# A change to a kernel

A Trainium2 kernel in Tile. Each change is traced through the code before it is run; then its result is given, and at the end why.

## The inputs

From the reference program:

~~~python
D_MODEL = 1024
BATCH = 1
SEQ = 256
DEPTH = 1
EPS = 1e-6
GRID_W = 64
D_MIX = D_MODEL
GLA_HEADS = 4
GLA_DK = 64
GLA_DV = 128
GLA_KEY_WIDTH = GLA_HEADS * GLA_DK
GLA_WIDTH = GLA_HEADS * GLA_DV
GLA_GATE_RANK = 16
GLA_GATE_NORM = 16.0
GLA_CHUNK = 64
ATT_HEADS = 8
ATT_KV_HEADS = 2
ATT_HEAD_DIM = 64
ATT_WIDTH = ATT_HEADS * ATT_HEAD_DIM
ATT_KV_WIDTH = ATT_KV_HEADS * ATT_HEAD_DIM
Q_BLOCK = 128
ROPE_THETA = 10000.0
N_GROUPS = 8
EXPERTS_PER_GROUP = 8
N_EXPERTS = N_GROUPS * EXPERTS_PER_GROUP
TOP_K = 2
D_EXPERT = 512
MOE_BLOCK = 128
IN_SIZES = (GLA_KEY_WIDTH, GLA_KEY_WIDTH, GLA_WIDTH, GLA_WIDTH,
            GLA_GATE_RANK, GLA_GATE_RANK,
            ATT_WIDTH, ATT_KV_WIDTH, ATT_KV_WIDTH)
D_IN = 2336
N_MEM = 256
NORM_EPS = 1e-6
NEG_INF = -1e30
MIX_WIDTH = D_MODEL
MOBA_WIDTH = MIX_WIDTH // 2
RET_WIDTH = MIX_WIDTH - MOBA_WIDTH
MOBA_HEAD_DIM = 64
MOBA_HEADS = MOBA_WIDTH // MOBA_HEAD_DIM
MOBA_BLOCK = 256
MOBA_TOPK = 3
MOBA_Q_BLOCK = 32
def setup_inputs(seed=0):
    out = dict(first_inputs(seed))
    for name, value in second_inputs(seed + 1).items():
        if name != "x":
            out[name + "_2"] = value
    return out
def setup_inputs(seed=0):
    import zlib
    import numpy as np
    out = dict(_drawn_inputs(seed))
    spreads = {}
    factors = {'gla_up_fwd_bias': 2.936,
     'gla_out_gain': 3.78,
     'q_norm_gain': 2.859,
     'k_norm_gain': 2.768,
     'b_group': 4.863,
     'b_expert': 5.897,
     'att_out_gain': 4.025,
     'norm2_gain': 2.816}
    for name, (base, spread) in spreads.items():
        noise = np.random.default_rng([zlib.crc32(name.encode()), seed]).standard_normal(out[name].shape)
        drawn = base * np.exp(spread * noise) if base else spread * noise
        out[name] = __import__('jax').numpy.asarray(drawn.astype(out[name].dtype))
    for name, factor in factors.items():
        out[name] = (out[name] * factor).astype(out[name].dtype)
    return out
~~~

## The kernel

This version passes the check below. Parts that the changes do not touch are left out, as marked.

~~~python
import numpy as np
from contextlib import ExitStack
import concourse.bass as bass
import concourse.tile as tile
from concourse import mybir
F32 = mybir.dt.float32
F32R = mybir.dt.float32r
I32 = mybir.dt.int32
U32 = mybir.dt.uint32
AF = mybir.ActivationFunctionType
ALU = mybir.AluOpType
AX = mybir.AxisListType
# ... lines 13 to 18 left out
    same = (s // 64) == (t // 64)
# ... lines 20 to 34 left out
    ss = np.stack([-sin, sin], -1).reshape(256, 64)
# ... lines 36 to 69 left out
class Stream:
    def __init__(self, tc, specs, look):
        self.tc, self.nc, self.look = tc, tc.nc, look
        self.parts = None
        self.tiles, self.units, self.raws, self.out = [], [], {}, {}
        for ap, K, N, ku, plain in specs:
            for k0 in range(0, K, K if plain else ku):
                self.units.append((len(self.tiles), k0, K if plain else ku, N, plain))
            self.tiles.append((ap, K, N, ku))
        self.limit, self.stop = len(self.units), len(self.tiles)
        self.nload = self.nsplit = self.pos = 0
        self.live, self.taken = {}, None
        self.regions, self.pool, self.most = [], None, 0
        self.pieces = lambda i: 1
    def unit_of(self, tile):
        return next((i for i, u in enumerate(self.units) if u[0] == tile), len(self.units))
    def region(self, pool, blocks, until):
        t = pool.tile([128, blocks, 2048], F32, name=f"raw{len(self.regions)}")
        self.regions.append([t, [True] * blocks, until])
# ... lines 89 to 91 left out
    def place(self, t):
# ... lines 93 to 95 left out
        for r in self.regions:
            found, i = [], 0
            while t < r[2] and len(found) < runs and i + n <= len(r[1]):
                if all(r[1][i:i + n]):
                    found.append(i)
# ... lines 101 to 151 left out
    def split(self, upto, pinned=False):
        nc = self.nc
        while self.nsplit < min(upto, self.limit):
# ... lines 155 to 159 left out
            else:
                hi, lo = self.parts(self.nsplit, kn, N)
                a = nc.scalar.activation(hi, w, AF.Copy)
                b = nc.vector.tensor_tensor(out=lo, in0=w, in1=hi.bitcast(F32), op=ALU.subtract)
# ... lines 164 to 166 left out
                self.out[self.nsplit] = (hi, lo)
# ... lines 168 to 182 left out
class Kern:
# ... lines 184 to 196 left out
    def sumsq(self, pool, x, j, tag):
        ss = pool.tile([128, 1], F32, tag=tag + "ss", name=tag + "ss")
        self.nc.scalar.activation(j, x, AF.Square, accum_out=ss)
        return ss
    def square(self, ss, x, j, n, scale=1.0 / 32):
        self.nc.scalar.activation(j[:, 512 * n:512 * n + 512], x, AF.Square, scale=scale, accum_out=ss[:, n:n + 1])
# ... lines 203 to 209 left out
    def bank(self, tag="p", name="pt"):
        return self.psum.tile([128, 512], F32, tag=tag, name=name, bufs=4 if tag == "p" else 1)
    def banks(self, a, name):
        return [self.bank(f"{a}{i}", f"{name}{i}") for i in range(2)]
    def split_ps(self, hi, lo, ps):
        self.nc.scalar.activation(hi, ps, AF.Copy)
        self.nc.vector.tensor_tensor(out=lo, in0=ps, in1=hi.bitcast(F32), op=ALU.subtract)
# ... lines 217 to 223 left out
    def to_feature(self, x, dst_hi, dst_lo, tt, kmajor=False, groups=(0, 1)):
        ts = slice(tt * 128, tt * 128 + 128)
        for g in groups:
            ks = slice(4 * g, 4 * g + 4)
            self.split_ps(dst_hi[:, ks, ts], dst_lo[:, ks, ts], self.turned(x, g, kmajor))
# ... lines 229 to 233 left out
    def mm3(self, ah, al, k, hi, lo, tt, po, N, first, last):
        nc = self.nc
        kn = hi.shape[1]
        for q in range(kn):
            a_h = ah[:, k + q, tt * 128:tt * 128 + 128]
            a_l = al[:, k + q, tt * 128:tt * 128 + 128]
            for n0 in range(0, N, 512):
                o = po[n0 // 512] if isinstance(po, (list, tuple)) else po
                w = min(512, N - n0)
                h, l = hi[:, q, n0:n0 + w], lo[:, q, n0:n0 + w]
# ... lines 244 to 246 left out
    def dense(self, ah, al, kof, outs, N, first, last):
        hi, lo = self.st.next()
        for tt, po in enumerate(outs):
            self.mm3(ah, al, kof, hi, lo, tt, po, N, first, last)
# ... lines 251 to 256 left out
    def phase_a(self):
# ... lines 258 to 268 left out
        x, xn = self.h, self.xn
# ... lines 270 to 288 left out
        for i, n in enumerate(("q_norm_gain", "k_norm_gain")):
# ... lines 290 to 303 left out
        for g in range(2):
            gs = slice(4 * g, 4 * g + 4)
            for tt in range(2):
                ts = slice(tt * 128, tt * 128 + 128)
                t = T.tile([128, 4, 128], F32, tag="s2", bufs=3, name="t")
# ... lines 309 to 312 left out
        for tt in range(2):
            j = A.tile([128, 1024], F32, tag="la", name="junk")
            ss = self.sumsq(T, x[:, tt, :], j, "x")
            r.append(self.rstd(T, ss, 1, 1.0 / 1024, "x"))
            t = T.tile([128, 1], F32, tag="r8", name="r8")
            nc.vector.tensor_scalar(t, r[tt], 0.125, None, op0=ALU.mult)
            r8.append(t)
        zat = self.zat = A.tile([128, 2, 672], F32, tag="zat", name="zat")
        av = self.av = A.tile([128, 2, 128], F32, name="av")
        self.mixed = [xn[:, tt, :] for tt in range(2)]
        def proj(N, *dst):
            ps = self.banks("y", "pp")
            self.dense_in(N, (uh, ul), ps)
            for tt in range(2):
                for d, o, f, s in dst:
                    w = d.shape[-1]
                    nc.scalar.activation(d[:, tt, :], ps[tt][:, o:o + w], f, scale=s[tt])
        proj(512, (zat[:, :, 0:512], 0, AF.Copy, r))
        proj(288, (zat[:, :, 512:672], 0, AF.Copy, r), (av, 160, AF.Copy, r))
# ... lines 332 to 335 left out
        proj(512, (qk[:, :, 0:256], 0, AF.Copy, r8), (qk[:, :, 256:512], 256, AF.Copy, r))
        self.gqa(qT, kT, ag, 0)
        gv = A.tile([128, 2, 512], F32, tag="gv", name="gv")
        proj(512, (gv, 0, AF.Copy, r))
# ... lines 340 to 342 left out
        for tt in range(2):
# ... lines 344 to 349 left out
        for tt in range(2):
            self.to_feature(self.mixed[tt], mh, ml, tt, kmajor=True, groups=(1,))
        self.gla(la, qk, gv, gg, og)
        self.py = [self.banks(t, "py") for t in ("y", "g")]
# ... lines 354 to 357 left out
        for tt in range(2):
# ... lines 359 to 373 left out
    def gqa_prep(self):
# ... lines 375 to 377 left out
        for tt in range(2):
            x = zat[:, tt, 32:672]
            x3 = x.rearrange("p (h d) -> p h d", d=64)
            sq = T.tile([128, 640], F32, tag="x10", name="sq", bufs=1)
            ss = T.tile([128, 10], F32, tag="ss10", name="ss10")
            nc.scalar.activation(sq, x, AF.Square)
            nc.vector.tensor_reduce(ss, sq.rearrange("p (h d) -> p h d", d=64), AX.X, ALU.add)
            r = self.rstd(T, ss, 10, 1.0 / 64, "qk")
            xn = T.tile([128, 10, 64], F32, tag="x10", name="xn10", bufs=1)
            nc.vector.tensor_tensor(out=xn, in0=x3, in1=r[:, :, None].to_broadcast([128, 10, 64]), op=ALU.mult)
            t1 = A.tile([128, 10, 64], F32, tag="gg", name="t10")
            t2 = A.tile([128, 10, 64], F32, tag="gv", name="u10")
            for i, hs in ((0, slice(0, 8)), (1, slice(8, 10))):
                nh = hs.stop - hs.start
                nc.vector.tensor_tensor(out=t1[:, hs, :], in0=xn[:, hs, :],
                                        in1=self.cg[:, tt, i:i + 1, :].to_broadcast([128, nh, 64]), op=ALU.mult)
                for a in range(2):
                    nc.vector.tensor_tensor(out=t2[:, hs, a::2], in0=xn[:, hs, 1 - a::2],
                                            in1=self.sg[:, tt, i:i + 1, a::2].to_broadcast([128, nh, 32]), op=ALU.mult)
            nc.vector.tensor_tensor(out=t1[:, 0:8, :], in0=t1[:, 0:8, :], in1=t2[:, 0:8, :], op=ALU.add)
            kd = T.tile([128, 2, 2, 64], F32, tag="x10", name="kd", bufs=1)
# ... lines 399 to 405 left out
            nc.scalar.activation(qT[:, :, ts], ps.rearrange("p (j t) -> p j t", j=4), AF.Copy)
# ... lines 407 to 411 left out
    def gqa(self, qT, kT, ag, tt):
# ... lines 413 to 416 left out
        for pair in ((0, 2), (1, 3), (4, 6), (5, 7)):
            ps = self.bank()
            b = 64 * (pair[0] % 2)
            for i, h in enumerate(pair):
# ... lines 421 to 424 left out
            P = T.tile([128, 2, 256], F32, tag="s2", bufs=3, name="P")
            for i, h in enumerate(pair):
                nc.scalar.activation(P[:, i, :], ps[:, i * 256:i * 256 + 256], AF.Exp, bias=m[:, i:i + 1],
                                     accum_out=sums[:, h:h + 1])
# ... lines 429 to 433 left out
            PT = T.tile([128, 512], F32, tag="s2", bufs=3, name="PT")
            nc.vector.tensor_copy(PT, pt)
            for i, h in enumerate(pair):
# ... lines 437 to 442 left out
        o = T.tile([128, 8, 64], F32, tag="s2", bufs=3, name="oatt")
        nc.vector.tensor_tensor(out=o, in0=po, in1=rs[:, :, None].to_broadcast([128, 8, 64]), op=ALU.mult)
        o = o.rearrange("p h d -> p (h d)")
        sq = T.tile([128, 640], F32, tag="x10", name="sqo", bufs=1)[:, 0:512]
        ss = self.sumsq(T, o, sq, "o")
        r = self.rstd(T, ss, 1, 1.0 / 512, "o")
        nc.vector.scalar_tensor_tensor(self.mixed[tt][:, 512:1024], o, r, ag, op0=ALU.mult, op1=ALU.mult)
    def decay(self, up, zT):
        nc, c, A, T = self.nc, self.c, self.A, self.TA
        la = A.tile([128, 2, 512], F32, tag="la", name="la")
        for tt in range(2):
# ... lines 454 to 458 left out
        for tt in range(2):
            nc.tensor.matmul(ps[tt], zT[:, tt * 128:tt * 128 + 128], up, start=True, stop=True)
            nc.scalar.activation(e[:, tt, :], ps[tt], AF.Abs)
        nc.scalar.activation(e, e, AF.Exp, scale=-1.0)
        nc.scalar.activation(e, e, AF.Ln, bias=1.0)
        for tt in range(2):
            nc.vector.scalar_tensor_tensor(la[:, tt, :], ps[tt], 0.0, e[:, tt, :], op0=ALU.min, op1=ALU.subtract)
        self.dump("la", la)
        return la
    def gla(self, la, qk, gv, gg, og):
# ... lines 469 to 473 left out
        S = A.tile([128, 2, 2, 256], F32, tag="qT", name="S")
# ... lines 475 to 477 left out
        for tt in range(2):
# ... lines 479 to 481 left out
            nc.scalar.activation(k3[:, tt, :], o3[:, 0:256], AF.Exp, scale=1.0 / 16)
# ... lines 483 to 491 left out
        for tt in range(2):
# ... lines 493 to 495 left out
            for j in range(2):
# ... lines 497 to 503 left out
                nc.scalar.activation(E[:, j, 0:256], pd[:, 0:256], AF.Exp, scale=1.0 / 16)
                nc.scalar.activation(E[:, j, 256:384], pd[:, 384:512], AF.Exp, scale=1.0 / 16)
                nc.scalar.activation(E[:, j, 384:512], pd[:, 0:128], AF.Exp, scale=-1.0 / 16)
                nc.scalar.activation(E[:, j, 512:640], pd[:, 384:512], AF.Exp, scale=-1.0 / 16)
                nc.scalar.activation(E[:, j, 640:768], pd[:, 256:384], AF.Exp, scale=1.0 / 16)
                nc.scalar.activation(q3[:, tt, j, :], o3, AF.Exp, scale=1.0 / 16)
            ps = self.bank()
            for i in range(4):
                nc.tensor.transpose(ps[:, i * 128:i * 128 + 128], qk[:, tt, i * 128:i * 128 + 128], c("ident"))
            for j in range(2):
                for o, col in ((0, j), (384, 2 + j)):
                    ev = E[:, j, o:o + 384].rearrange("p (n t) -> p n t", n=3)
                    nc.vector.tensor_tensor(out=ev, in0=ev,
                                            in1=ps[:, None, col * 128:col * 128 + 128].to_broadcast([128, 3, 128]),
                                            op=ALU.mult)
                nc.vector.tensor_tensor(out=q3[:, tt, j, :], in0=q3[:, tt, j, :], in1=ps[:, j * 128:j * 128 + 128],
                                        op=ALU.mult)
            W = T.tile([128, 512], F32, tag="s2", bufs=3, name="W")
            for par in range(2):
                b = slice(64 * par, 64 * par + 64)
                p1, p2 = self.bank(), self.bank()
                for j in range(2):
                    for d, (ko, qo) in enumerate(((384, 0), (512, 256))):
                        nc.tensor.matmul(p1[:, (2 * d + j) * 128:(2 * d + j) * 128 + 128], E[b, j, ko:ko + 128],
                                         E[b, j, qo:qo + 128], start=True, stop=True, skip_group_check=True)
                    nc.tensor.matmul(p2[:, j * 128:j * 128 + 128], E[b, j, 640:768], E[b, j, 128:256],
                                     start=True, stop=True, skip_group_check=True)
                avw = AB[:, 0, :].rearrange("p (j a t) -> p j a t", j=2, a=2)[:, :, par, :]
                bv = AB[:, 1, :].rearrange("p (j a t) -> p j a t", j=2, a=2)[:, :, par, :]
                p1v = p1.rearrange("p (d j t) -> p d j t", d=2, j=2)
                p2v = p2[:, 0:256].rearrange("p (j t) -> p j t", j=2)
                nc.vector.copy_predicated(avw, mf, p1v[:, 0])
                nc.vector.copy_predicated(bv, mb, p1v[:, 1])
                nc.scalar.activation(avw[0:64, :, 64:128], p2v[0:64, :, 64:128], AF.Copy)
                nc.scalar.activation(avw[64:128, :, 0:64], p2v[64:128, :, 0:64], AF.Copy)
                nc.vector.tensor_tensor(out=W.rearrange("p (j a t) -> p j a t", j=2, a=2)[:, :, par, :], in0=avw, in1=bv,
                                        op=ALU.add)
            po = self.bank()
            for j in range(2):
                nc.tensor.matmul(po[:, 256 * j:256 * j + 256], q3[:, tt, j, :], S[:, tt, j, :],
                                 start=(j == 0), stop=False, skip_group_check=True)
            for h in range(4):
                hs = slice(128 * h, 128 * h + 128)
                nc.tensor.matmul(po[:, hs], W[:, hs], gv[:, tt, hs], start=False, stop=(h == 3), skip_group_check=True)
            o = self.mixed[tt][:, 0:512]
            o4 = o.rearrange("p (h e) -> p h e", h=4)
            sq = T.tile([128, 640], F32, tag="x10", name="sqg", bufs=1)[:, 0:512]
            nc.scalar.activation(sq, po, AF.Square)
            ss = T.tile([128, 4], F32, tag="ss4", name="ss4")
            nc.vector.tensor_tensor(out=o, in0=gg[:, tt, :], in1=po, op=ALU.mult)
            nc.vector.tensor_reduce(ss, sq.rearrange("p (h e) -> p h e", h=4), AX.X, ALU.add)
            r = self.rstd(T, ss, 4, 1.0 / 128, "g4")
            nc.vector.tensor_tensor(out=o4, in0=o4, in1=r[:, :, None].to_broadcast([128, 4, 128]), op=ALU.mult)
    def by_tile(self, acts, outs):
        n = len(acts)
        units = [self.st.next(n - 1 - i) for i in range(n)]
        for tt, po in enumerate(outs):
            for b in range(2):
                self.by_bank(acts, units, tt, b, po[b])
    def by_bank(self, acts, units, tt, b, po):
        nc, n = self.nc, len(acts)
        ts, bs = slice(tt * 128, tt * 128 + 128), slice(512 * b, 512 * b + 512)
        for i, ((ah, al, k), (hi, lo)) in enumerate(zip(acts, units)):
            a_h, a_l, h, l = ah[:, k, ts], al[:, k, ts], hi[:, 0, bs], lo[:, 0, bs]
            nc.tensor.matmul(po, a_h, h, start=False, stop=False)
            nc.tensor.matmul(po, a_h, l, start=False, stop=False)
            nc.tensor.matmul(po, a_l, h, start=False, stop=(i == n - 1))
    def phase_r(self):
        nc, io, c, st, Ap = self.nc, self.io, self.c, self.st, self.Ap
        h, xn, g2 = self.h, self.xn, self.g2
        M = self.M = self.pool("M", 2, "right")
        E1 = self.E1 = self.pool("E1", 1, "right")
        mh, ml, py = self.mh, self.ml, self.py
        wr = M.tile([128, 8, 72], F32, name="wr", bufs=1)
        rb = M.tile([128, 72], F32, name="rb", bufs=1)
        self.row(rb[:, 0:8], io["b_group"][0], nc.gpsimd)
        self.row(rb[:, 8:72], io["b_expert"][0], nc.gpsimd)
        nc.gpsimd.dma_start(wr[:, :, 0:8], io["w_group"][0].rearrange("(k p) g -> p k g", k=8))
        nc.gpsimd.dma_start(wr[:, :, 8:72], io["w_expert"][0].rearrange("(k p) g -> p k g", k=8))
        ss = [M.tile([128, 2], F32, name=f"ss{tt}", bufs=1) for tt in range(2)]
        acts = [(mh, ml, i) for i in range(4)]
        units = []
        st.split(self.marks[0] - 1)
        xT = M.tile([128, 8, 256], F32, tag="xs", name="xT")
        j = M.tile([128, 2, 1024], F32, tag="xs", name="junk2")
        def kt(name, *shape, dt=F32):
            return M.tile([128, 2] + list(shape), dt, name=name, bufs=1)
        lg, v, pen = kt("lg", 72), kt("v", 64), kt("pen", 8)
        mg, me, fg, fe = (kt(n, 8) for n in ("mg", "me", "fg", "fe"))
        ig, ie = (kt(n, 8, dt=U32) for n in ("ig", "ie"))
        o1, o2, sel, key, g64 = self.o1, self.o2, self.sel, self.key, self.g64 = [
            kt(n, 64) for n in ("o1", "o2", "sel", "key", "g64")]
        eg = kt("eg", 8)
        gs, d = kt("gs"), kt("d")
        p1, p2 = self.p1, self.p2 = kt("p1"), kt("p2")
        gl = lg[:, :, 0:8]
        slots = c("slots")
        pl, pc = self.banks("y", "pl"), self.bank()
        tt_, stt, ts_ = nc.vector.tensor_tensor, nc.vector.scalar_tensor_tensor, nc.vector.tensor_scalar
        rr = []
        def halves(n):
            return slice(512 * n, 512 * n + 512)
        def added(tt, n):
            tt_(out=h[:, tt, halves(n)], in0=py[tt][n], in1=h[:, tt, halves(n)], op=ALU.add)
            tt_(out=xn[:, tt, halves(n)], in0=h[:, tt, halves(n)], in1=g2[:, halves(n)], op=ALU.mult)
            self.square(ss[tt], h[:, tt, halves(n)], j[:, tt], n)
        def turned(tt, n):
            nc.scalar.activation(xT[:, 4 * n:4 * n + 4, tt * 128:tt * 128 + 128], self.turned(xn[:, tt], n), AF.Copy)
        def logits(tt, n):
            for k in range(4 * n, 4 * n + 4):
                nc.tensor.matmul(pl[tt][:, 0:72], xT[:, k, tt * 128:tt * 128 + 128], wr[:, k, :],
                                 start=(k == 0), stop=(k == 7), skip_group_check=True)
# ... lines 616 to 632 stand in the diff
        def best(x, m, i, f):
            nc.vector.max(out=m, in_=x)
            nc.vector.max_index(out=i, in_max=m, in_values=x)
            nc.vector.tensor_copy(f, i)
        def grouped(tt):
            best(gl[:, tt], mg[:, tt], ig[:, tt], fg[:, tt])
        def chosen(tt):
            ts_(pen[:, tt], slots[:, 0:8], fg[:, tt, 0:1], -1e30, op0=ALU.not_equal, op1=ALU.mult)
            tt_(out=v[:, tt].rearrange("p (g e) -> p g e", g=8), in0=lg[:, tt, 8:72].rearrange("p (g e) -> p g e", g=8),
                in1=pen[:, tt, :, None].to_broadcast([128, 8, 8]), op=ALU.add)
            best(v[:, tt], me[:, tt], ie[:, tt], fe[:, tt])
            ts_(o1[:, tt], slots[:, 0:64], fe[:, tt, 0:1], None, op0=ALU.is_equal)
            stt(sel[:, tt], slots[:, 0:64], fe[:, tt, 1:2], o1[:, tt], op0=ALU.is_equal, op1=ALU.add)
        bf = c("before")
        S0 = M.tile([128, 2, 256], F32R, tag="S", name="S0", bufs=1)
        self.S0 = S0.bitcast(F32)
        pg = self.pg = [b.rearrange("p (k s) -> p k s", k=2) for b in self.banks("g", "pg") + [self.bank(), self.bank()]]
        def ranked(tt):
            o = pc[:, 64 * tt:64 * tt + 64]
            nc.tensor.matmul(o, bf[:, 0:128], sel[:, tt], start=True, stop=(tt == 0), skip_group_check=True)
            if tt:
                nc.tensor.matmul(o, bf[:, 128:256], sel[:, 0], start=False, stop=True, skip_group_check=True)
        def placed(tt):
            stt(key[:, tt], pc[:, 64 * tt:64 * tt + 64], 1.0, sel[:, tt], op0=ALU.add, op1=ALU.mult)
            self.onehot(0, S0, (tt,))
        with self.tc.manual_schedule():
            for tt in range(2):
                self.to_feature(self.mixed[tt], mh, ml, tt, kmajor=True, groups=(0,))
            units += [st.next(3 - i) for i in range(4)]
            st.limit = self.marks[1]
            st.region(E1, 2, self.until(FALLBACK_AT + 1))
            st.fill()
            self.by_bank(acts, units, 0, 0, py[0][0])
            self.by_bank(acts, units, 0, 1, py[0][1])
            added(0, 0)
            added(0, 1)
            self.by_bank(acts, units, 1, 0, py[1][0])
            turned(0, 0)
            added(1, 0)
# ... lines 672 to 679 stand in the diff
            self.e2 = st.regions[-1][0]
            st.fill()
            logits(0, 0)
            turned(1, 0)
# ... lines 684 to 692 stand in the diff
            ranked(0)
            scaled(1)
# ... lines 695 to 706 stand in the diff
                                 skip_group_check=True)
            nc.vector.tensor_reduce(d[:, 0:1], pc[:, 128:192], AX.X, ALU.max)
            nc.vector.tensor_copy(self.maxcount, d[:, 0:1])
        def gates():
            tt_(out=eg, in0=gl, in1=mg[:, :, 0:1].to_broadcast([128, 2, 8]), op=ALU.subtract)
            tt_(out=d, in0=me[:, :, 1], in1=me[:, :, 0], op=ALU.subtract)
            nc.scalar.activation(eg, eg, AF.Exp)
            nc.scalar.activation(d, d, AF.Exp)
            nc.vector.tensor_reduce(gs, eg, AX.X, ALU.add)
            stt(p1, d, 1.0, gs, op0=ALU.add, op1=ALU.mult)
            nc.vector.reciprocal(p1, p1)
            tt_(out=p2, in0=d, in1=p1, op=ALU.mult)
            tt_(out=o2, in0=sel, in1=o1, op=ALU.subtract)
            tt_(out=g64, in0=o1, in1=p1[:, :, None].to_broadcast([128, 2, 64]), op=ALU.mult)
            tt_(out=v, in0=o2, in1=p2[:, :, None].to_broadcast([128, 2, 64]), op=ALU.mult)
            tt_(out=g64, in0=g64, in1=v, op=ALU.add)
        self.keys = keys
        self.gates = gates
    def until(self, e):
        return self.first_tile + self.tile_of[e]
    def onehot(self, g, S, tts=(0, 1)):
        for tt in tts:
            self.nc.vector.tensor_tensor(out=S[:, tt].rearrange("p (e s) -> p e s", e=8),
                                         in0=self.c("slots")[:, None, 1:33].to_broadcast([128, 8, 32]),
                                         in1=self.key[:, tt, 8 * g:8 * g + 8, None].to_broadcast([128, 8, 32]),
                                         op=ALU.is_equal)
    def gathered(self, S, pg, tt, ks=range(8)):
        for k in ks:
            b = pg[k // 2 % len(pg)]
            self.nc.tensor.matmul(b[:, k % 2, :], self.xn[:, tt, k::8], S[:, tt], start=(tt == 0 and k % 2 == 0),
                                  stop=(tt == 1), skip_group_check=True)
    def evacuated(self, xs, pg, k0):
        for i, p in enumerate(pg):
            o = xs[:, k0 + 2 * i:k0 + 2 * i + 2]
            if i % 2:
                self.nc.vector.tensor_copy(o, p)
            else:
                self.nc.scalar.activation(o, p, AF.Copy)
    def up_gate(self, xs, w, bank="p"):
        r, (a, b) = w
        lo, d = min(a, b), abs(a - b)
        ps = self.bank(bank)
        for k in range(8):
            for j in range(4):
                self.nc.tensor.matmul(ps[32 * j:32 * j + 32, 0:256], xs[:, k, :],
                                      self.pair(r, lo, d, 512 * k + 128 * j, 128), start=(k == 0), stop=(k == 7),
                                      skip_group_check=True)
        g, u = ps[:, 0:128], ps[:, 128:256]
        return (g, u) if a < b else (u, g)
    def pair(self, r, lo, d, o, n):
        i = o // 2048
        return r[:, lo + i:lo + i + d + 1:d, o % 2048:o % 2048 + n]
    def gated(self, g, u):
        nc, M = self.nc, self.M
        sg = M.tile([128, 128], F32, tag="sg", name="sg")
        hp = M.tile([128, 4, 32], F32, tag="hp", name="hp")
        hT = M.tile([128, 4, 32], F32, tag="hT", name="hT")
        nc.scalar.activation(sg, g, AF.Silu)
        nc.vector.tensor_tensor(out=hp.rearrange("p m q -> p q m"), in0=u.rearrange("p (q m) -> p q m", m=4),
                                in1=sg.rearrange("p (q m) -> p q m", m=4), op=ALU.mult)
        nc.vector.transpose(hT.rearrange("p m s -> p (m s)"), hp.rearrange("p m q -> p (m q)"))
        return hT
    def down(self, hT, r, ys, e, bank="p"):
        nc = self.nc
        py = self.bank(bank)
        for m in range(4):
            for q in range(4):
                nc.tensor.matmul(py[32 * q:32 * q + 32, 0:256], hT[:, m, :], r[:, m, 256 * q:256 * q + 256],
                                 start=(m == 0), stop=(m == 3), skip_group_check=True)
        o = slice(32 * (e % 4), 32 * (e % 4) + 32)
        for q in range(4):
            nc.vector.tensor_copy(ys[o, 256 * q:256 * q + 256], py[32 * q:32 * q + 32, 0:256])
    def turned_back(self, Sg, b):
        nc = self.nc
        ST = self.M.tile([128, 256], F32, tag="ST", name="ST")
        pt = self.bank()
        for tt in range(2):
            nc.tensor.transpose(pt[:, tt * 128:tt * 128 + 128], Sg[:, tt, 128 * b:128 * b + 128], self.c("ident"))
        nc.vector.tensor_copy(ST, pt[:, 0:256])
        return ST
    def scatter(self, ys, ST):
        nc, h = self.nc, self.h
        for tt in range(2):
            pa = self.banks("y", "pa")
            for n in range(2):
                ns = slice(512 * n, 512 * n + 512)
                nc.tensor.matmul(pa[n], ST[:, tt * 128:tt * 128 + 128], ys[:, ns], start=True, stop=True)
                o = h[:, tt, ns]
                nc.vector.tensor_tensor(out=o, in0=pa[n], in1=o, op=ALU.add)
    def experts(self):
        nc, M, st = self.nc, self.M, self.st
        def new(tag, *shape, bufs=2):
            return M.tile([128] + list(shape), F32, tag=tag, name=tag, bufs=bufs)
        xs = new("xs", 8, 256)
        self.evacuated(xs, self.pg, 0)
        S, Sg, nxt, ys, wait = self.S0, None, None, None, []
        for e in range(64):
            g, i = divmod(e, 8)
            if i == 0 and e:
                xs, nxt = nxt, None
            if i % 4 == 0:
                ys = new("ys", 1024)
            gu = self.up_gate(xs[:, :, 32 * i:32 * i + 32], st.next(), "y0" if e == 63 else "p")
# ... lines 810 to 817 left out
            if i == 1:
                Sg = new("Sg", 2, 256, bufs=1)
                nc.vector.tensor_tensor(out=Sg.rearrange("p t (e s) -> p t e s", e=8),
# ... lines 821 to 823 left out
            if i in (2, 6):
                ST = self.turned_back(Sg, i // 4)
            if g < 7:
                if i == 3:
                    S = new("S", 2, 256, bufs=1)
                    self.onehot(g + 1, S)
                if i in (5, 6):
                    if i == 5:
                        nxt = new("xs", 8, 256)
                    ks = range(4 * (i - 5), 4 * (i - 5) + 4)
                    pg = [b.rearrange("p (k s) -> p k s", k=2) for b in self.banks("g", "pg")]
                    for tt in range(2):
                        self.gathered(S, pg, tt, ks)
                    self.evacuated(nxt, pg, ks[0])
# ... lines 838 to 848 left out
            if e == 63:
                return self.last_expert(hT, ys, ST)
            self.down(hT, st.next(), ys, e)
            st.release()
            if i % 4 == 3:
                wait.append((ys, ST))
# ... lines 855 to 864 left out
    def last_gains(self):
        nc, io = self.nc, self.io
        self.row(self.xn[:, 0, :], io["final_gain"], nc.gpsimd)
        g = self.M.tile([8, 2, 128], F32, tag="S", name="g", bufs=1)
# ... lines 869 to 877 left out
    def others(self, banks):
        for b in banks:
# ... lines 880 to 885 left out
            self.pT.append(p)
    def last_expert(self, hT, ys, ST):
        nc, M, st, h = self.nc, self.M, self.st, self.h
        pT = self.pT
        self.down(hT, st.next(), ys, 63, "y1")
# ... lines 891 to 895 left out
        for k in range(8):
            nc.tensor.matmul(pT[k // 2][:, k % 2, :], ys[:, k * 128:k * 128 + 128], ST, start=False, stop=True,
                             skip_group_check=True)
        for b in range(4):
            ks = (2 * b, 2 * b + 1)
            for k in ks:
                nc.scalar.activation(hh[:, k, :], pT[b][:, k % 2, :], AF.Copy, scale=self.gcol[:, k:k + 1])
            for k in ks:
                nc.vector.scalar_tensor_tensor(hl[:, k, :], pT[b][:, k % 2, :], self.gcol[:, k:k + 1],
                                               hh[:, k, :].bitcast(F32), op0=ALU.mult, op1=ALU.subtract)
            if b != 2:
                st.split(C0 + 2 + min(b, 2))
        def back(tt):
            for n in range(2):
                ns = slice(512 * n, 512 * n + 512)
                pa = self.bank()
                nc.tensor.matmul(pa, ST[:, tt * 128:tt * 128 + 128], ys[:, ns], start=True, stop=True)
# ... lines 913 to 922 left out
        H, j = self.H, self.xn[:, 1, :]
        ss, r = [], []
        for t in "xn":
            for tt in range(2):
                ss.append(self.sumsq(H, h[:, tt, :], j, f"{t}{tt}"))
                r.append(self.rstd(H, ss[-1], 1, 1.0 / 1024, f"{t}{tt}"))
            if t == "x":
                for tt in range(2):
                    nc.vector.scalar_tensor_tensor(h[:, tt, :], h[:, tt, :], r[tt], self.xn[:, 0, :], op0=ALU.mult,
                                                   op1=ALU.mult)
                    st.split(C0 + 7 + tt)
        self.rr, self.rr8 = [], []
        for tt in range(2):
            a, b = (H.tile([128, 1], F32, name=f"{n}{tt}") for n in ("rr", "rr8"))
            nc.vector.tensor_tensor(out=a, in0=r[tt], in1=r[2 + tt], op=ALU.mult)
            nc.vector.tensor_scalar(b, a, 0.125, None, op0=ALU.mult)
            self.rr.append(a)
            self.rr8.append(b)
# ... lines 941 to 944 left out
        for tt in range(2):
            self.nc.scalar.activation(self.mqk[:, tt, 512:1024], self.second[tt], AF.Copy, scale=self.rr[tt])
    def parts_c(self):
# ... lines 948 to 950 left out
        def parts(i, kn, N):
            return tuple(PC.tile([128, kn, N], F32R, tag=t, name=f"{t}{i}") for t in ("hi", "lo"))
        self.st.parts = parts
    def open_c(self):
# ... lines 955 to 957 left out
        self.close(self.M, self.RG)
# ... lines 959 to 961 left out
        for tt in range(2):
            self.nc.scalar.activation(self.mqk[:, tt, 0:512], self.first[tt], AF.Copy, scale=self.rr8[tt])
        st.pool, st.most, st.stop = R, RAW - 4, len(st.tiles)
        st.fill()
    def pool(self, name, bufs, side="left"):
        return self.tc.alloc_tile_pool(name=name, bufs=bufs, side=side, reuse_waits="tile")
# ... lines 968 to 970 left out
    def setup(self, ctx):
        tc, nc, io = self.tc, self.nc, self.io
        self.psum = ctx.enter_context(tc.tile_pool(name="ps", bufs=4, space=PSUM))
        K = self.K = ctx.enter_context(tc.tile_pool(name="K", bufs=1))
        self.h = K.tile([128, 2, 1024], F32, name="h")
        self.xn = K.tile([128, 2, 1024], F32, name="xn")
# ... lines 977 to 983 left out
        for i, f in enumerate((specs_a, specs_m, specs_c)):
            for ap, K, N, ku in f(io):
                n = K // 2 if K * N > 2048 and i != 1 else K
                for k in range(0, K, n):
                    specs.append((ap if n == K else ap[:, k:k + n], n, N, min(n, ku), i == 1))
            marks.append(len(specs))
# ... lines 990 to 999 left out
    def fallback(self):
        tc, nc, c, io, h, xn = self.tc, self.nc, self.c, self.io, self.h, self.xn
# ... lines 1002 to 1007 left out
        def new(tag, *shape, bufs=1):
            return F.tile([128] + list(shape), F32, tag=tag, name=tag, bufs=bufs)
        def load(w, e, kn):
            t = new("fw", 2, kn, bufs=2)
            return t, lambda k0: nc.sync.dma_start(
                t, w[bass.ds(e, 1), :, k0:k0 + 2, :].rearrange("o p k f -> (o p) k f"))
        with tc.If(most > cap):
            base, at, x = new("base", 1), new("at", 2, 2), new("x", 64)
            for tt in range(2):
                for i, o in enumerate((self.o1, self.o2)):
                    nc.vector.scalar_tensor_tensor(x, c("slots")[:, 0:64], 256.0, self.key[:, tt], op0=ALU.mult,
                                                   op1=ALU.add)
# ... lines 1020 to 1022 left out
            with tc.For_i(0, 64, 1) as e:
                with tc.For_i(0, 2, 1):
                    S, Sg, place = new("S", 2, n), new("Sg", 2, n), new("place", n)
                    nc.vector.tensor_scalar(place, c("slots")[:, 1:n + 1], base, None, op0=ALU.add)
                    for tt in range(2):
# ... lines 1028 to 1030 left out
                        nc.vector.tensor_scalar(Sg[:, tt], S[:, tt], self.p1[:, tt:tt + 1], None, op0=ALU.mult)
                        nc.vector.scalar_tensor_tensor(Sg[:, tt], t, self.p2[:, tt:tt + 1], Sg[:, tt], op0=ALU.mult,
                                                       op1=ALU.add)
                        nc.vector.tensor_tensor(out=S[:, tt], in0=S[:, tt], in1=t, op=ALU.add)
                    xs = new("xs", 8, n)
                    for k in range(8):
                        ps = self.bank()
                        for tt in range(2):
                            nc.tensor.matmul(ps[:, 0:n], xn[:, tt, k::8], S[:, tt], start=(tt == 0), stop=(tt == 1))
                        nc.vector.tensor_copy(xs[:, k], ps[:, 0:n])
                    sb = []
                    for w in (G, U):
                        ps = self.bank()
                        for q in range(4):
                            t, go = load(w, e, 512)
                            go(2 * q)
                            for k in range(2):
                                nc.tensor.matmul(ps[0:n, :], xs[:, 2 * q + k, :], t[:, k, :],
                                                 start=(q == 0 and k == 0), stop=(q == 3 and k == 1))
                        s = new("fu" if sb else "fg", 512)
                        nc.scalar.activation(s[0:n], ps[0:n], AF.Copy if sb else AF.Silu)
                        sb.append(s)
# ... lines 1053 to 1066 left out
                    ys = new("ys", 1024)
                    for b in range(2):
                        nc.vector.tensor_copy(ys[0:n, 512 * b:512 * b + 512], py[b][0:n])
                    for tt in range(2):
                        ps = self.bank()
                        nc.tensor.transpose(ps[0:n, 0:128], Sg[:, tt], c("ident"))
                        ST = new("ST", 128)
                        nc.vector.tensor_copy(ST[0:n], ps[0:n, 0:128])
                        for b in range(2):
                            pa = self.bank()
                            nc.tensor.matmul(pa, ST[0:n], ys[0:n, 512 * b:512 * b + 512], start=True, stop=True)
# ... lines 1078 to 1097 left out
        for tt in range(2):
            nc.gpsimd.dma_start(self.mv[:, tt, :], io["mem_2"][0, tt * 128:tt * 128 + 128, :])
    def mem_norm(self, tt):
        nc, M, x = self.nc, self.M, self.mv[:, tt, :]
        j = self.mk[:, 0:4, :].rearrange("p k t -> p (k t)")
        ss = self.sumsq(M, x, j, "m")
        r = self.rstd(M, ss, 1, 1.0 / 1024, "m")
# ... lines 1105 to 1131 left out
    def residual(self, acts, py, dh, dl, gp, gpn, xg, dense, out):
        nc, T, x, st = self.nc, self.T, self.h, self.st
        halves = [slice(0, 512), slice(512, 1024)]
# ... lines 1135 to 1138 left out
        j = T.tile([128, 1024], F32, tag="junk", name="junk", bufs=1)
        ss = [T.tile([128, 2], F32, tag="xs2", name="xs2") for tt in range(2)]
        r, pv = [], {}
        def square(tt, n):
            self.square(ss[tt], py[tt][n], j, n)
        def scaled(tt, n, to, g):
            nc.vector.scalar_tensor_tensor(to, py[tt][n], r[tt], g[:, halves[n]], op0=ALU.mult, op1=ALU.mult)
        def added(tt, n):
            o = t[tt][:, halves[n]]
            nc.vector.tensor_tensor(out=o, in0=xg[:, tt, halves[n]], in1=o, op=ALU.add)
        def high(tt, n):
            pv[tt, n] = self.turned(t[tt], n)
            nc.scalar.activation(dh[:, 4 * n:4 * n + 4, ts[tt]], pv[tt, n], AF.Copy)
        def low(tt, n):
            o = slice(4 * n, 4 * n + 4)
            nc.vector.tensor_tensor(out=dl[:, o, ts[tt]], in0=pv[tt, n], in1=dh[:, o, ts[tt]].bitcast(F32),
                                    op=ALU.subtract)
        def update(tt):
            for n in range(2):
                scaled(tt, n, t[tt][:, halves[n]], gp)
            nc.vector.tensor_tensor(out=x[:, tt, :], in0=x[:, tt, :], in1=t[tt], op=ALU.add)
        def factor(tt):
            ss = self.sumsq(T, x[:, tt, :], j, "n")
            out.append(self.rstd(T, ss, 1, 1.0 / 1024, "n"))
        with self.tc.manual_schedule():
            for tt in range(2):
                for n in range(2):
                    self.by_bank(acts, units, tt, n, py[tt][n])
                    square(tt, n)
                r.append(self.rms_of(T, ss[tt], "x"))
                for n in range(2 - tt):
                    scaled(tt, n, t[tt][:, halves[n]], gpn)
                    added(tt, n)
            high(0, 0)
            high(0, 1)
            self.warm(5)
            low(0, 0)
            scaled(1, 1, t[1][:, halves[1]], gpn)
            high(1, 0)
            self.warm(2)
            low(1, 0)
# ... lines 1180 to 1182 left out
            low(0, 1)
            high(1, 1)
            update(0)
            low(1, 1)
            st.look = 4
            for i, _ in enumerate(dense):
# ... lines 1189 to 1198 left out
        for tt in range(2):
# ... lines 1200 to 1205 left out
    def phase_c(self):
# ... lines 1207 to 1215 left out
        rr, rr8 = self.rr, self.rr8
# ... lines 1217 to 1220 left out
        def proj(*dst, ps=None):
# ... lines 1222 to 1224 left out
            for tt in range(2):
                for d, o, f, s in dst:
                    w = d.shape[-1]
                    nc.scalar.activation(d[:, tt, :], ps[tt][:, o:o + w], f, scale=s[tt])
        def turned(g, hi, lo):
            for tt in range(2):
                ts = slice(tt * 128, tt * 128 + 128)
                self.split_ps(hi[:, :, ts], lo[:, :, ts], self.turned(self.mix[tt], g))
        self.moba_prep(mqk, mqT, mkT)
        proj((mv, 0, AF.Copy, rr))
        self.moba(mqT, mkT, mv, 0)
        proj((rqk[:, :, 0:256], 0, AF.Copy, rr), (rqk[:, :, 256:512], 256, AF.Copy, rr8))
        self.moba(mqT, mkT, mv, 1)
        ret = self.retain_prep(rqk)
        proj((rv, 0, AF.Copy, rr))
        xg = self.xn
# ... lines 1241 to 1243 left out
        for tt in range(2):
            o = slice(tt * 128, tt * 128 + 128)
            self.split_ps(m1[:, 0, :, o], m1[:, 1, :, o], self.mix[tt][:, 0:512].rearrange("p (j t) -> p j t", j=4))
        proj((rg, 0, AF.Silu, rr))
        for tt in range(2):
            o = self.mix[tt][:, 512:1024]
            nc.vector.tensor_tensor(out=o, in0=o, in1=rg[:, tt, :], op=ALU.mult)
        for tt in range(2):
# ... lines 1252 to 1260 left out
        py = [self.banks(t, "py") for t in ("y", "g")]
# ... lines 1262 to 1270 left out
        def scores(hd):
# ... lines 1272 to 1280 left out
            for tt in range(2):
                nc.vector.tensor_tensor(out=m[:, tt:tt + 1], in0=m[:, tt:tt + 1], in1=rc[tt], op=ALU.mult)
                nc.scalar.activation(P[:, tt, :], ps[:, 256 * tt:256 * tt + 256], AF.Exp, bias=m[:, tt:tt + 1],
                                     scale=rc[tt], accum_out=s[:, tt:tt + 1])
# ... lines 1285 to 1288 left out
        def queries():
            for i in range(2):
                ps = [self.bank(), self.bank()]
                for u, _ in enumerate(self.dense_t(hh, hl, ps, 8, 2, 4)):
                    if i and u in (1,2):
                        Ps.append(scores(len(Ps)))
                    yield
                for b in range(2):
                    o = 4 * i + 2 * b
                    nc.scalar.activation(qT[:, o:o + 2, :], ps[b].rearrange("p (b t) -> p b t", b=2), AF.Copy,
                                         scale=0.0625)
# ... lines 1300 to 1307 left out
        for hd in range(4):
            if len(Ps) < min(4, hd + 2):
                Ps.append(scores(len(Ps)))
# ... lines 1311 to 1329 left out
        py = [self.banks(t, "py") for t in ("y", "g")]
# ... lines 1331 to 1339 left out
        gu.append([self.bank(), self.bank()])
# ... lines 1341 to 1343 left out
        for tt in range(2):
# ... lines 1345 to 1349 left out
        py = [self.banks(t, "py") for t in ("y", "g")]
        rf32 = []
        for tt in range(2):
            t = T.tile([128, 1], F32, tag="rf32", name="rf32")
            nc.vector.tensor_scalar(t, rf[tt], 1.0 / 32, None, op0=ALU.mult)
            rf32.append(t)
        fs = []
        for j in range(12):
            if 1 < j < 11:
                gu.append([self.bank(), self.bank()])
# ... lines 1360 to 1368 left out
            if j < 11:
# ... lines 1370 to 1378 left out
                fs.append((fh, fl))
        for tt in range(2):
            j = T.tile([128, 1024], F32, tag="junk", name="junk", bufs=1)
            t = T.tile([128, 1024], F32, tag="u", name="t")
            ss = T.tile([128, 2], F32, tag="xs2", name="xs2")
            halves = [slice(0, 512), slice(512, 1024)]
            for n, ns in enumerate(halves):
                self.square(ss, py[tt][n], j, n, rf32[tt])
# ... lines 1387 to 1389 left out
            for ns, q in zip(halves, (nc.sync, nc.scalar)):
# ... lines 1391 to 1393 left out
    def dense_t(self, ah, al, ps, K, ku, nb):
        nc = self.nc
        for k0 in range(0, K, ku):
            hi, lo = self.st.next()
            for q in range(ku):
                k = k0 + q
                for w, a in ((hi, ah), (lo, ah), (hi, al)):
                    for b in range(nb):
                        nc.tensor.matmul(ps[b // 2][:, b % 2 * 256:b % 2 * 256 + 256], w[:, q, b * 128:b * 128 + 128],
                                         a[:, k, :], start=(k == 0 and b % 2 == 0 and w is hi and a is ah),
# ... lines 1404 to 1414 left out
    def moba_prep(self, mqk, qT, kT):
        nc, c, T = self.nc, self.c, self.T
        for tt in range(2):
            t1 = T.tile([128, 16, 16], F32, tag="r1", name="r1", bufs=1)
            t2 = T.tile([128, 16, 16], F32, tag="r2", name="r2", bufs=1)
            self.rotate(mqk[:, tt, :].rearrange("p (h d) -> p h d", d=64), t1, t2, "mcos", "msin", tt, 16, 8)
            ts = slice(tt * 128, tt * 128 + 128)
            for a, dst in ((0, qT), (1, kT)):
# ... lines 1423 to 1429 left out
                else:
                    nc.scalar.activation(dst[:, :, ts], pv, AF.Copy)
    def moba(self, qT, kT, mv, tt):
# ... lines 1433 to 1436 left out
        for g in range(2):
            js = (2 * g, 2 * g + 1)
            ps = [self.bank().rearrange("p (j s) -> p j s", j=2) for a in range(2)]
            for i, j in enumerate(js):
# ... lines 1441 to 1445 left out
            for a in range(2):
# ... lines 1447 to 1453 left out
                for i in range(2):
                    nc.scalar.activation(P[:, i, 0:n], ps[a][:, i, 0:n], AF.Exp, bias=m[:, i:i + 1],
                                         accum_out=sums[:, i:i + 1])
# ... lines 1457 to 1467 left out
                PT.append(t)
            for i, j in enumerate(js):
# ... lines 1470 to 1474 left out
        nc.scalar.activation(self.mix[tt][:, 0:512], po.rearrange("p j t -> p (j t)"), AF.Copy)
    def retain_prep(self, rqk):
# ... lines 1477 to 1483 left out
        for tt in range(2):
            t1 = T.tile([128, 8, 64], F32, tag="s1", name="s1", bufs=1)
            t2 = T.tile([128, 8, 64], F32, tag="s2", name="s2", bufs=1)
# ... lines 1487 to 1499 left out
            nc.scalar.activation(qT[:, :, ts], pv[:, 0], AF.Copy)
            nc.vector.tensor_copy(kT[:, :, ts], pv[:, 1])
            if tt:
# ... lines 1503 to 1506 left out
                nc.scalar.activation(qdT, ps[:, 0:256].rearrange("p (j t) -> p j t", j=2), AF.Copy)
# ... lines 1508 to 1522 left out
    def retain(self, ret, rv):
        nc, c, C, T = self.nc, self.c, self.C, self.T
        aT, qdT, kd = ret
        S = C.tile([128, 2, 256], F32, name="S2")
# ... lines 1527 to 1534 left out
        for tt in range(2):
# ... lines 1536 to 1544 left out
            sq = T.tile([128, 512], F32, tag="s1", name="sq", bufs=1)
            nc.scalar.activation(sq, po, AF.Square)
# ... lines 1547 to 1550 left out
            for h in range(4):
                nc.scalar.activation(o[:, h, :], po[:, 128 * h:128 * h + 128], AF.Copy, scale=r[:, h:h + 1])
# ... lines 1553 to 1566 left out
def specs_m(io):
# ... lines 1568 to 1572 left out
    for e in range(64):
        out += [((G[e], U[e]), 8, 512, 8), (D[e], 4, 1024, 4)]
        if e in KV_OF:
            i = KV_OF.index(e)
            out.append((w[:, :, 256 * i:256 * i + 256], 8, 256, 8))
    return out
def specs_c(io):
# ... lines 1580 to 1589 left out
    for j in range(12):
        if j < 11:
            out.append((w[:, :, :, j, :], 8, 512, 2))
        if j:
            out.append((d[:, 2 * j - 2:2 * j, :], 2, 1024, 1))
# ... lines 1595 to 1628 left out
~~~

## The check

Each version is built for the chip and then run in the instruction-level simulator with its race detector on. The run must end, and the outputs must be finite and agree with the reference within bounds. A version can fail by a data race, a semaphore race, a deadlock, NaN or inf, wrong values, a read of memory that it has not written, or a refusal by the build. The simulator fills memory that was never written with NaN and refuses most reads of bytes that still belong to an earlier tile. Tile gives a tile its slot at its first write; tiles of one tag take their slots in the order in which the code first writes them, while other ready work may be reordered; a deadlock over slots is found when the kernel is built.

## Change 1, to the kernel above

~~~diff
--- before.py
+++ after.py
@@ -616,17 +616,18 @@
         def scaled(tt):
             stt(lg[:, tt, :], pl[tt][:, 0:72], rr[tt], rb, op0=ALU.mult, op1=ALU.add)
         xp = []
-        def parted(tt):
+        def high(tt):
             if not xp:
                 xp.append(M.tile([128, 2, 1024], F32R, tag="xs", name="xh"))
-            hi, lo = xp[0][:, tt], M.tile([128, 1024], F32R, tag="ys", name="xl")
+            nc.scalar.activation(xp[0][:, tt], xn[:, tt], AF.Copy, scale=rr[tt])
+        def low(tt):
+            lo = M.tile([128, 1024], F32R, tag="ys", name="xl")
             nc.scalar.activation(xn[:, tt], xn[:, tt], AF.Copy, scale=rr[tt])
-            nc.scalar.activation(hi, xn[:, tt], AF.Copy)
-            nc.gpsimd.tensor_tensor(out=lo, in0=xn[:, tt], in1=hi.bitcast(F32), op=ALU.subtract)
-            xp.append((hi, lo))
-        def gathered(tt, ks):
-            for k in ks:
-                for i, x in enumerate(xp[1 + tt]):
+            nc.gpsimd.tensor_tensor(out=lo, in0=xn[:, tt], in1=xp[0][:, tt].bitcast(F32), op=ALU.subtract)
+            xp.append(lo)
+        def gathered(tt):
+            for i, x in enumerate((xp[0][:, tt], xp[1 + tt])):
+                for k in range(8):
                     nc.tensor.matmul(pg[k // 2][:, k % 2, :], x[:, k::8], S0[:, tt],
                                      start=(tt == 0 and k % 2 == 0 and i == 0), stop=(tt == 1 and i == 1),
                                      skip_group_check=True)
@@ -672,8 +673,8 @@
             self.by_bank(acts, units, 1, 1, py[1][1])
             turned(0, 1)
             rr.append(self.rms_of(M, ss[0], "x0"))
+            high(0)
             added(1, 1)
-            parted(0)
             self.close(Ap, self.X)
             E2 = self.E2 = self.pool("E2", 1)
             st.region(E2, 6, self.until(KV_AT - 5))
@@ -684,9 +685,11 @@
             logits(0, 1)
             scaled(0)
             turned(1, 1)
+            low(0)
             logits(1, 0)
             rr.append(self.rms_of(M, ss[1], "x1"))
-            parted(1)
+            high(1)
+            low(1)
             grouped(0)
             chosen(0)
             logits(1, 1)
@@ -695,12 +698,12 @@
             grouped(1)
             placed(0)
             self.warm(2)
-            gathered(0, range(8))
+            gathered(0)
             chosen(1)
             ranked(1)
             placed(1)
             self.warm(2)
-            gathered(1, range(8))
+            gathered(1)
         def keys():
             for tt in range(2):
                 nc.tensor.matmul(pc[:, 128:192], bf[:, 128:256], sel[:, tt], start=(tt == 0), stop=(tt == 1),
~~~

### Trace

1. The hunks, in order.
   - Hunk 1: `parted` becomes `high(tt)`, which writes `xp[0][:, tt]` (tag "xs", F32R [128,2,1024]) with scale `rr[tt]`, and `low(tt)`, which rescales `xn[:, tt]` in place and writes `xl` (tag "ys"). `gathered` loses `ks` and puts the high/low loop outside the k loop, over the four `pg` banks.
   - Hunk 2: `high(0)` now stands before `added(1, 1)`; `parted(0)` after it is gone.
   - Hunk 3: `low(0)` comes after `turned(1, 1)`; `high(1)` and `low(1)` come after the second `rms_of`.
   - Hunk 4: both calls of `gathered` drop their range.

2. Names and indices. `xp` gets `xh` at index 0 in `high(0)`, then `xl` of tile 0 at 1 and of tile 1 at 2. `gathered(0)` reads `xp[0][:, 0]` and `xp[1]`; `gathered(1)` reads `xp[0][:, 1]` and `xp[2]`. Both `low` calls precede the first `gathered`. The local `gathered` takes one argument and both calls give one, while the method `self.gathered` is a separate name. The names resolve.

3. Is the arithmetic kept? Before, `xn` was scaled and then copied to `hi`. Now `high` writes xn·rr directly into F32R, and `low` writes xn·rr in fp32 and subtracts the stored high part. The Trainium skill gives ACTIVATE as `func(scale * in + bias)` with fp32 arithmetic, and the same scale operand is used twice. Hence high plus low still represents the scaled row. `high(0)` reads `xn[:, 0]` before `low(0)` overwrites it, and `high(1)` precedes `low(1)`.

4. Does the in-place scaling of `xn` come too early for the transposes, which need unscaled rows? `turned(0, 0)` and `turned(0, 1)` are issued before `low(0)`, and `turned(1, 0)` and `turned(1, 1)` before `low(1)`. The logits receive `rr[tt]` later in `scaled`, as before. The tracked read-then-write dependencies on `xn` hold this order.

5. PSUM flags in the new `gathered`. Each bank holds two 256-column halves, k even and k odd.
   - First trip, tt=0, i=0, k=0: start is true, so bank 0 has its bits cleared and columns 0–255 are written. k=1: no start, the bits of columns 256–511 are clear, and they are overwritten.
   - Middle, k=4 with i=0: start clears bank 2 only.
   - tt=0, i=1, k=0..7: no start, so all sixteen matmuls of that tile accumulate.
   - Last, tt=1, i=1, k=7: accumulate with stop.
   Each bank sees one start, at its first matmul, so no partial sum is lost by the interchange.

6. Operand legality. ScalarE reads and writes SBUF with a [128,1] scale from `rms_of`. GpSimd subtracts two SBUF operands into SBUF; PSUM is not touched. `rr[0]` exists before `high(0)`, since `rms_of(M, ss[0], "x0")` is the line above, and `ss[0]` was filled by `added(0, 0)` and `added(0, 1)`.

7. Tag "ys": pool M has `bufs=2`, and the two `xl` tiles are the first printed users in the block. `low(0)` and `low(1)` take the two slots. They are readable until `gathered`; the next "ys" tile is made in `experts`. No third tile is wanted inside the block.

8. Tag "xs" is also `bufs=2`, with users `xT`, `junk2` (`j`), then `xh`. First writes in the code: `added(0, 0)` calls `self.square(... j[:, tt], n)`, so `j` takes one slot; `turned(0, 0)` writes `xT`, which takes the other. Who still needs them when `high(0)` writes `xh`?
   - `xT`: `turned(1, 0)` and `turned(1, 1)` still write it, and `logits(1, 1)` reads it well after.
   - `j`: `added(1, 1)` still writes `j[:, 1]` columns 512–1023 through `self.square`. That is its last use.
   Before the change, `parted(0)` followed `added(1, 1)`, so `j` had no use left and `xh` took its slot. After it, both slots have accessors later in the code than `high(0)`.

9. Could `xh` wait while the remaining work goes ahead? The release of `j` depends on all its accessors, including the square in `added(1, 1)`. That square and `high(0)` are both `nc.scalar.activation`, on the same ScalarE queue, which is strict FIFO. If they are issued as written, `high(0)` stands first and waits for a slot whose release needs the square behind it. The other slot offers no escape: `xT` needs `turned(1, 0)`, also ScalarE work placed later.

10. Would a scheduler swap them? Ready work may normally be reordered, and then `added(1, 1)` could run first and free `j`. This block, however, is inside `with self.tc.manual_schedule():`, whose name and use, with hand-placed `self.warm(2)` calls, indicate that the written order is kept. Its body is not printed, so this is an inference. Under the written order, the cycle is `xh` write → release of `j` → square of `added(1, 1)` → `xh` write.

11. `high(1)` asks for no new slot, because `xp` is already filled. `evacuated` later takes a further "xs" tile after the block, by which time `xT` has been released by its last logits; that adds no second cycle.

12. Weighing. The values, flags and names hold. The moved first write of `xh` is met on every run, with both "xs" slots still owed to later ScalarE instructions, and the fixed order leaves it no way out. The forecast is a slot deadlock found at build. The remaining chance of passing lies in `manual_schedule` allowing the square to overtake.

Verdict before the run: it deadlocks (chance of passing: 21 in 100).

### Result

The version deadlocked.

~~~text
DeadlockException: Deadlock detected!
Tile xh_1198 (needed by I-1199, InstActivation from kernel.py::622) is waiting for a slot of tag 'xs' of pool 'M' (bufs=2); all of that tag's slots are held by junk2_1074, xT_1073.
If the tiles on a line above must be live at the same time, raise bufs= for their tag or give some of them another tag.
  line 1628, in kernel: with tile.TileContext(nc) as tc:
~~~

## Trying a fix

Steps 8 to 10 found this fault: xh_1198, the write in `high(0)`, wants an 'xs' slot while junk2_1074 and xT_1073 hold both. The line `high(0)` must follow `added(1, 1)`, the last use of `j`; a third buffer would cost SBUF space.

~~~diff
--- before.py
+++ after.py
@@ -674,6 +674,6 @@
             turned(0, 1)
             rr.append(self.rms_of(M, ss[0], "x0"))
+            added(1, 1)
             high(0)
-            added(1, 1)
             self.close(Ap, self.X)
             E2 = self.E2 = self.pool("E2", 1)
~~~

After the swap every square into `junk2` precedes the first write of `xh`, so its slot comes free while `xT` keeps the other. No tile is added and no space total moves. The two `xl` tiles still fit the two 'ys' slots, and each `pg` bank still has one start. A fault hidden behind the build error, in the direct F32R write from `xn` or the reordered `gathered`, is possible but unlikely. Chance of passing: 93 in 100.

The patched version passed the check.

The pass confirms that `high(0)` after `added(1, 1)` lets the build find a slot for `xh`; the outputs were then checked in the simulator only, as the patched version was not run on a chip. The patch cures the fault for the check. It gives up placing the high copy of tile 0 before the last square, but keeps the high/low split and the new loop order. "must follow `added(1, 1)`" is too strong: another tag for one of these tiles, which the message offers, could free `high(0)` from that order.

## Why change 1 failed

The rule that decides the case is that a tag has `bufs` slots and a slot is freed only after all accessors of its tile. It comes from Tile's slot allocation. Before the change `parted(0)`, which held the first write of `xh`, came after `added(1, 1)`, the last use of `j`, so one slot could be released without waiting for any later line.

On a chip. The build stops while the instructions are being ordered, so no program exists and nothing reaches a chip.

The trace in hindsight. Steps 8 and 9 decided it. Step 5 is false in "No start, so all sixteen matmuls of that tile accumulate": its trip tt=0, i=1, k=0..7 is eight matmuls that accumulate; the eight with i=0 overwrote. The no-lost-sum result is unaffected. Step 10 rested on a guess about `manual_schedule`, whose body is not printed; the deadlock settles that the square did not overtake `high(0)` here. The trace named no second fault, and the patched version showed none.

To carry over. When a tile's first write is moved earlier in a hand-ordered block, list the tiles holding its tag's slots at that point and check that a slot is still empty or that at least one of these tiles has no accessor placed later.
